# A change to a kernel

A Trainium2 kernel in Tile for eight cores. Each change is traced through the code before it is run; then its result is given, and at the end why.

## The inputs

From the reference program:

~~~python
D_MODEL = 1024
BATCH = 1
SEQ = 128
DEPTH = 2
DEC_BATCH = 1
DEC_SEQ = 128
PAST_LEN = 128
GRID_W = 64
N_MIXERS = 2
N_CONV_LAYERS = (DEPTH + 1) // 2
N_ATTN_LAYERS = DEPTH // 2
CONV_WIDTH = 31
CONV_PAD = CONV_WIDTH // 2
N_HEADS = 16
N_KV_HEADS = 4
HEAD_DIM = 64
GQA_GROUP = N_HEADS // N_KV_HEADS
ATTN_WIDTH = N_HEADS * HEAD_DIM
WINDOW = 128
BAND_BLOCK = WINDOW
ROPE_THETA = 10000.0
ROPE_PAIRS = HEAD_DIM // 4
N_EXPERTS = 64
N_EXPERT_GROUPS = 8
TOPK_GROUPS = 4
TOP_K = 8
D_EXPERT = 256
D_SHARED = 256
ROUTED_SCALE = 2.5
MOE_BLOCK = 128
NORM_EPS = 1e-6
N_ADA = 6
kernel_name = 'hybrid_conv_swa_moe_diffusion_step'
~~~

The reference program's inputs, by name, type and shape, before any split over the cores:

~~~text
x_prompt: bfloat16 [1, 128, 1024]
x_sample: bfloat16 [1, 128, 1024]
cache_k: bfloat16 [1, 1, 128, 4, 64]
cache_v: bfloat16 [1, 1, 128, 4, 64]
c: bfloat16 [1, 1024]
c_ctx: bfloat16 [1024]
ada_w: bfloat16 [2, 1024, 6144]
ada_b: bfloat16 [2, 6144]
norm_mix: bfloat16 [2, 1024]
norm_ffn: bfloat16 [2, 1024]
conv_w1: bfloat16 [1, 1024, 2048]
conv_b1: bfloat16 [1, 2048]
conv_dw: bfloat16 [1, 31, 1024]
conv_dw_b: bfloat16 [1, 1024]
conv_norm: bfloat16 [1, 1024]
conv_w2: bfloat16 [1, 1024, 1024]
conv_b2: bfloat16 [1, 1024]
attn_wqkv: bfloat16 [1, 1024, 1536]
attn_q_norm: bfloat16 [1, 64]
attn_k_norm: bfloat16 [1, 64]
attn_sink: bfloat16 [1, 16]
attn_wo: bfloat16 [1, 1024, 1024]
router_w: bfloat16 [2, 1024, 64]
router_bias: bfloat16 [2, 64]
exp_w_gate: bfloat16 [2, 64, 1024, 256]
exp_w_up: bfloat16 [2, 64, 1024, 256]
exp_w_down: bfloat16 [2, 64, 256, 1024]
sh_w_gate: bfloat16 [2, 1024, 256]
sh_w_up: bfloat16 [2, 1024, 256]
sh_w_down: bfloat16 [2, 256, 1024]
~~~

## The kernel

This version passes the check below. Lines that stand in the diff are not repeated here, as marked.

~~~python
import numpy as np
import concourse.bass as bass
from concourse import mybir
from concourse.kernels.custom_comms.mesh import tile_mesh_allgather_device, tile_mesh_alltoall_device
BF = mybir.dt.bfloat16
F32 = mybir.dt.float32
ACT = mybir.ActivationFunctionType
ALU = mybir.AluOpType
AX = mybir.AxisListType
M8 = ("core_a", "core_b", "hbm")
# ... lines 11 to 16 stand in the diff
        "ada_b": (None, M8),
        "conv_dw": (None, None, M8),
        "conv_dw_b": (None, M8),
        "cache_k": (None, None, None, ("core_a", "core_b"), None),
        "cache_v": (None, None, None, ("core_a", "core_b"), None),
        "attn_sink": (None, M8),
        "exp_w_gate": (None, M8, None, None),
        "exp_w_up": (None, M8, None, None),
        "exp_w_down": (None, M8, None, None),
        "sh_w_gate": (None, None, M8),
        "sh_w_up": (None, None, M8),
        "sh_w_down": (None, M8, None),
    }
def _rope_tables():
    inv = 10000.0 ** (-np.arange(16, dtype=np.float32) / np.float32(16))
    t = np.arange(128)
    row, col = (t // 64).astype(np.float32), (t % 64).astype(np.float32)
    out = np.zeros((128, 2, 64), np.float32)
    for i, pos in enumerate((row, col)):
        ang = pos[:, None] * inv[None, :].astype(np.float32)
        c, s = np.cos(ang), np.sin(ang)
        o = 32 * i
        out[:, 0, o:o + 16] = c
        out[:, 0, o + 16:o + 32] = c
        out[:, 1, o:o + 16] = -s
        out[:, 1, o + 16:o + 32] = s
    return out.reshape(128, 128)
class Loader:
    def __init__(self, tc, depth):
        self.tc, self.depth, self.sent = tc, depth, []
    def __call__(self, out, in_):
        d = self.tc.nc.sync.dma_start(out=out, in_=in_)
        if len(self.sent) >= self.depth:
            self.tc.add_manual_dep(
                d.ins, self.sent[-self.depth].ins.name,
                mybir.DependencyInfo(mybir.DependencyClass.Sync, mybir.DependencyReason.DATA),
                reason="load depth")
        self.sent.append(d)
# ... lines 55 to 60 stand in the diff
        tc.sbuf_pool(name="b2p", bufs=7) as b2p,
        tc.sbuf_pool(name="f4p", bufs=6) as f4p,
        tc.sbuf_pool(name="ew", bufs=8) as ewp,
# ... lines 64 to 73 stand in the diff
        def f4():
            return f4p.tile([128, 8, 129], F32, name="f4")
        def b2():
            return b2p.tile([128, 8, 128], BF, name="b2")
        def gather(out, in_):
            tile_mesh_allgather_device(tc, out, in_, "R p f -> S p R f", replica_groups=G)
        def kp(a):
            return a.rearrange("(k p) f -> p k f", p=128)
        def ew():
            return ewp.tile([128, 3, 2048], BF, name="ew")
        early = ew()[:].rearrange("p a b -> p (a b)")
# ... lines 85 to 120 stand in the diff
        def load_small(l):
            load(rw[l][:], kp(ins["router_w"][l]))
            load(shg[l][:, :, 0:32], kp(ins["sh_w_gate"][l]))
# ... lines 124 to 132 stand in the diff
                w = ew()
                for i, nm in enumerate(("exp_w_gate", "exp_w_up")):
                    d = w[:, i].rearrange("p (k f) -> p k f", k=8)
                    v = kp(ins[nm][l, e])
                    for q in range(2):
                        load(d[:, 4 * q:4 * q + 4], v[:, 4 * q:4 * q + 4])
                d = w[:, 2].rearrange("p (k f) -> p k f", k=2)
                v = kp(ins["exp_w_down"][l, e])
                for q in range(2):
# ... lines 142 to 156 stand in the diff
            load(kc[:, i], ins["cache_k"][0, 0, :, 0])
        load(vc[:], ins["cache_v"][0, 0, :, 0])
        nw = wk.tile([128, 3, 64], BF, name="nw")
        load(nw[:, 0], ins["attn_q_norm"][0].partition_broadcast(128))
        load(nw[:, 1], ins["attn_q_norm"][0].partition_broadcast(128))
        load(nw[:, 2], ins["attn_k_norm"][0].partition_broadcast(128))
        snk = wk.tile([128, 2], BF, name="snk")
        load(snk[:], ins["attn_sink"][0].partition_broadcast(128))
# ... lines 165 to 170 stand in the diff
                         pattern=[[-1, 128]], channel_multiplier=1)
        ident = cp.tile([128, 128], BF, name="ident")
        V.tensor_copy(ident[:], ident_f[:])
        one = cp.tile([128, 1], BF, name="one")
# ... lines 175 to 183 stand in the diff
        sc = cp.tile([128, 2, 16], BF, name="sc")
# ... lines 185 to 255 stand in the diff
            for s in range(2):
                for x in range(2):
                    for d in range(8):
                        T.matmul(ps[:, s], sh[:, x, d, s:s + 1].to_broadcast([128, 128]), w[:, d],
                                 start=(x == 0 and d == 0), stop=(x == 1 and d == 7))
            out = cp.tile([128, 2, n], F32, name=name)
# ... lines 262 to 288 stand in the diff
            t8 = t((128, 8), "t8")
# ... lines 290 to 303 stand in the diff
                for e in range(e4, e4 + 4):
# ... lines 305 to 348 stand in the diff
                V.tensor_tensor(hh[:], sg[:], uw[:], ALU.mult)
                return hh
            def down(e, hh):
                wd = experts[e][:, 2].rearrange("p (k f) -> p k f", k=2)
                for d in range(8):
                    for f in range(2):
                        T.matmul(acc[:, d], wd[:, f, 128 * d:128 * d + 128], hh[:, f], start=False,
# ... lines 356 to 367 stand in the diff
                sl = slice(2 * q, 2 * q + 2)
# ... lines 369 to 378 stand in the diff
            xsq = b2()
            xss = wk.tile([128, 1], F32, name=f"xss{s}")
            A_.activation(xsq[:].rearrange("p a b -> p (a b)"), xt[:, s], ACT.Square, accum_out=xss[:])
            y = f4()
            xp = bank((128, 8, 128), BF)
            for d in range(8):
# ... lines 385 to 487 stand in the diff
                    T.matmul(qp[:], src_[:, k], wq[:, k], start=(x == 0 and k == 0), stop=(x == 1 and k == 7))
            qkv = t((128, 256), "qkv")
# ... lines 490 to 503 stand in the diff
            if s == 0:
                V.tensor_tensor(h3(qkb[:, 0:192]), h3(qw[:]), ssb, ALU.mult)
            else:
                t1 = t((128, 192), "t1")
                t2 = t((128, 192), "t2")
                V.tensor_tensor(h3(t1[:]), h3(qw[:]), rope[:, 0].unsqueeze(1).to_broadcast([128, 3, 64]), ALU.mult)
                qs = qw[:].rearrange("p (h g two d) -> p h g two d", h=3, two=2, d=16)
                ts = t2[:].rearrange("p (h g two d) -> p h g two d", h=3, two=2, d=16)
                rs_ = rope[:, 1].rearrange("p (g two d) -> p g two d", two=2, d=16)
                for two in range(2):
                    for g_ in range(2):
                        V.tensor_tensor(ts[:, :, g_, two], qs[:, :, g_, 1 - two],
# ... lines 516 to 527 stand in the diff
            nm = t((128, 2), "nm")
            den = t((128, 2), "aden")
            es = t((128, 2), "es")
            p32 = f4()[:].rearrange("p a b -> p (a b)")[:, 0:2 * n].rearrange("p (a b) -> p a b", a=2)
            sp = [bank((128, n)) for hh in range(2)]
            for hh in range(2):
                rr = slice(64 * hh, 64 * hh + 64)
                T.matmul(sp[hh][:, 0:128], qkT[rr, 0], qkT[rr, 1], start=True, stop=True)
                if s == 1:
                    T.matmul(sp[hh][:, 128:256], qkT[rr, 0], kcT[rr], start=True, stop=True)
            for hh in range(2):
                V.tensor_reduce(mx[:, hh:hh + 1], sp[hh][:], AX.X, ALU.max)
            V.scalar_tensor_tensor(mx[:], mx[:], 0.125, snkf[:], ALU.mult, ALU.max)
# ... lines 541 to 550 stand in the diff
                for i in range(m):
# ... lines 552 to 557 stand in the diff
                T.matmul(op[rr], vb[:], pT[:, hh, 0], start=True, stop=(s == 0))
                if s == 1:
# ... lines 560 to 596 stand in the diff
~~~

## The check

Each version is built for the chip and then run in the instruction-level simulator with its race detector on. The run must end, and the outputs must be finite and agree with the reference within bounds. A version can fail by a data race, a semaphore race, a deadlock, NaN or inf, wrong values, a read of memory that it has not written, or a refusal by the build. The simulator fills memory that was never written with NaN and refuses most reads of bytes that still belong to an earlier tile. Tile gives a tile its slot at its first write; tiles of one tag take their slots in the order in which the code first writes them, while other ready work may be reordered; a deadlock over slots is found when the kernel is built.

## Change 1, to the kernel above

~~~diff
--- before.py
+++ after.py
@@ -11,6 +11,8 @@
 G = [list(range(8))]
 EPS = 1e-6
 NE = 8
+NPE = 21
+DEPTH = 4
 def input_shard_spec():
     return {
         "ada_w": (None, None, M8),
@@ -55,6 +57,7 @@
         return d
 def kernel(tc, ins, outs):
     nc = tc.nc
+    E = mybir.EngineType
     with (
         tc.sbuf_pool(name="const", bufs=1) as cp,
         tc.sbuf_pool(name="wk", bufs=1) as wk,
@@ -64,10 +67,12 @@
         tc.sbuf_pool(name="hp", bufs=3) as hp,
         tc.psum_pool(name="accp", bufs=2) as accp,
         tc.psum_pool(name="bank", bufs=4) as bankp,
+        tc.manual_schedule(engines={E.PE, E.DVE, E.Activation, E.Pool}),
     ):
         pid = nc.sync.partition_id()
         pidv = nc.vector.partition_id()
-        load = Loader(tc, 4)
+        pidp = nc.gpsimd.partition_id()
+        load = Loader(tc, DEPTH)
         V, A_, P_, T = nc.vector, nc.scalar, nc.gpsimd, nc.tensor
         def bank(shape=(128, 512), dt=F32):
             return bankp.tile(list(shape), dt, name="bk")
@@ -85,36 +90,38 @@
         xt = early[:, 0:2048].rearrange("p (s f) -> p s f", s=2)
         dg = early[:, 2048:2048 + 31 * 128].rearrange("p (j f) -> p j f", j=31)
         r8 = lambda a: a.rearrange("(r c) -> r c", c=128)
-        va = wk.tile([64, 128], BF, name="va")
-        vb_ = wk.tile([64, 128], BF, name="vbb")
+        va = wk.tile([32, 128], BF, name="va")
+        vb_ = wk.tile([96, 128], BF, name="vbb")
         V.memset(va[:], 0.0)
         V.memset(vb_[:], 0.0)
         aw = [ew()[:].rearrange("p a b -> p (a b)").rearrange("p (k f) -> p k f", k=8) for l in range(2)]
         awv = [kp(ins["ada_w"][l]) for l in range(2)]
-        A_.dma_start(out=va[0:8], in_=r8(ins["c_ctx"][:]))
-        A_.dma_start(out=va[8:16], in_=r8(ins["c"][0]))
-        A_.dma_start(out=xt[:, 0], in_=ins["x_prompt"][0])
-        A_.dma_start(out=xt[:, 1], in_=ins["x_sample"][0])
-        P_.dma_start(out=va[48:60], in_=ins["ada_b"].rearrange("l (r c) -> (l r) c", c=128))
-        P_.dma_start(out=va[16:32], in_=ins["norm_mix"].rearrange("l (r c) -> (l r) c", c=128))
+        sy = nc.sync
+        for q in range(4):
+            sy.dma_start(out=aw[0][:, 2 * q:2 * q + 2], in_=awv[0][:, 2 * q:2 * q + 2])
+            if q == 0:
+                A_.dma_start(out=va[0:8], in_=r8(ins["c_ctx"][:]))
+                A_.dma_start(out=va[8:16], in_=r8(ins["c"][0]))
+                A_.dma_start(out=va[16:28], in_=ins["ada_b"].rearrange("l (r c) -> (l r) c", c=128))
+        sy.dma_start(out=xt[:, 0], in_=ins["x_prompt"][0])
+        sy.dma_start(out=xt[:, 1], in_=ins["x_sample"][0])
+        P_.dma_start(out=vb_[43:59], in_=ins["norm_mix"].rearrange("l (r c) -> (l r) c", c=128))
         b1 = ins["conv_b1"][0].rearrange("(h r c) -> h r c", h=2, c=128)
-        def load_ada(l):
-            for q in range(4):
-                load(aw[l][:, 2 * q:2 * q + 2], awv[l][:, 2 * q:2 * q + 2])
-        load_ada(0)
         w1 = wk.tile([128, 8, 2, 128], BF, name="w1")
         w1v = ins["conv_w1"][0].rearrange("(k p) (h c) -> p k h c", p=128, h=2)
         for h in range(2):
             load(w1[:, :, 1 - h], w1v[:, :, 1 - h, bass.ds(pid * 128, 128)])
-        load(va[32:48], ins["norm_ffn"].rearrange("l (r c) -> (l r) c", c=128))
-        load(vb_[0:31], ins["conv_dw"][0])
-        load(vb_[31:32], ins["conv_dw_b"][:, :])
-        load(vb_[32:40], r8(ins["conv_norm"][0]))
-        load(vb_[40:41], r8(ins["conv_b2"][0])[bass.ds(pid, 1)])
-        load(vb_[41:42], b1[0, bass.ds(pid, 1)])
-        load(vb_[42:43], b1[1, bass.ds(pid, 1)])
+        P_.dma_start(out=vb_[0:31], in_=ins["conv_dw"][0])
+        P_.dma_start(out=vb_[59:75], in_=ins["norm_ffn"].rearrange("l (r c) -> (l r) c", c=128))
+        P_.dma_start(out=vb_[32:40], in_=r8(ins["conv_norm"][0]))
+        sy.dma_start(out=vb_[31:32], in_=ins["conv_dw_b"][:, :])
+        sy.dma_start(out=vb_[40:41], in_=r8(ins["conv_b2"][0])[bass.ds(pid, 1)])
+        sy.dma_start(out=vb_[41:42], in_=b1[0, bass.ds(pid, 1)])
+        sy.dma_start(out=vb_[42:43], in_=b1[1, bass.ds(pid, 1)])
         w2 = wk.tile([128, 8, 128], BF, name="w2")
         load(w2[:], kp(ins["conv_w2"][0])[:, :, bass.ds(pid * 128, 128)])
+        for q in range(4):
+            load(aw[1][:, 2 * q:2 * q + 2], awv[1][:, 2 * q:2 * q + 2])
         rw = [wk.tile([128, 8, 64], BF, name=f"rw{l}") for l in range(2)]
         shg = [wk.tile([128, 8, 64], BF, name=f"shg{l}") for l in range(2)]
         shd = [wk.tile([64, 1024], BF, name=f"shd{l}") for l in range(2)]
@@ -124,9 +131,15 @@
             load(shg[l][:, :, 32:64], kp(ins["sh_w_up"][l]))
             load(shd[l][32:64], ins["sh_w_down"][l])
         load_small(0)
+        load_small(1)
         rb = wk.tile([128, 2, 64], BF, name="rb")
         load(rb[:], ins["router_bias"][:, :].partition_broadcast(128))
-        load_ada(1)
+        wq = wk.tile([128, 8, 256], BF, name="wq")
+        wqv = kp(ins["attn_wqkv"][0])
+        load(wq[:, :, 0:128], wqv[:, :, bass.ds(pid * 128, 128)])
+        kvh = pid // 2
+        load(wq[:, :, 128:192], wqv[:, :, bass.ds(kvh * 64 + 1024, 64)])
+        load(wq[:, :, 192:256], wqv[:, :, bass.ds(kvh * 64 + 1280, 64)])
         def load_experts(l):
             res = []
             for e in range(NE):
@@ -142,15 +155,8 @@
                     load(d[:, q], v[:, q])
                 res.append(w)
             return res
-        wq = wk.tile([128, 8, 256], BF, name="wq")
-        wqv = kp(ins["attn_wqkv"][0])
-        load(wq[:, :, 0:128], wqv[:, :, bass.ds(pid * 128, 128)])
-        kvh = pid // 2
-        load(wq[:, :, 128:192], wqv[:, :, bass.ds(kvh * 64 + 1024, 64)])
-        load(wq[:, :, 192:256], wqv[:, :, bass.ds(kvh * 64 + 1280, 64)])
         wo = wk.tile([128, 8, 128], BF, name="wo")
         load(wo[:], kp(ins["attn_wo"][0])[:, :, bass.ds(pid * 128, 128)])
-        load_small(1)
         kc = wk.tile([128, 2, 64], BF, name="kc")
         vc = wk.tile([128, 64], BF, name="vc")
         for i in range(2):
@@ -165,6 +171,7 @@
         rope_d = nc.inline_tensor(_rope_tables(), name="rope_tab")
         rope = wk.tile([128, 2, 64], F32, name="rope")
         load(rope[:].rearrange("p a b -> p (a b)"), rope_d[:, :])
+        ex0 = load_experts(0)
         ident_f = cp.tile([128, 128], F32, name="ident_f")
         P_.memset(ident_f[:], 0.0)
         P_.affine_select(out=ident_f[:], in_=ident_f[:], compare_op=ALU.not_equal, fill=1.0, base=0,
@@ -175,9 +182,14 @@
         V.memset(one[:], 1.0)
         mhalf = cp.tile([128, 1], F32, name="mhalf")
         V.memset(mhalf[:], -0.5)
-        vp = bank((128, 64), BF)
-        T.transpose(vp[:], va[:], ident[0:64, 0:64])
-        vec = cp.tile([128, 64], F32, name="vec")
+        upad = [wk.tile([128, 2, 158], BF, name=f"upad{s}") for s in range(2)]
+        uf = [wk.tile([128, 158], F32, name=f"uf{s}") for s in range(2)]
+        for s in range(2):
+            V.memset(upad[s][:], 0.0)
+            V.memset(uf[s][:], 0.0)
+        vp = bank((128, 32), BF)
+        T.transpose(vp[:], va[:], ident[0:32, 0:32])
+        vec = cp.tile([128, 32], F32, name="vec")
         V.tensor_copy(vec[:], vp[:])
         sc32 = cp.tile([128, 16], F32, name="sc32")
         A_.activation(sc32[:], vec[:, 0:16], ACT.Silu)
@@ -185,71 +197,76 @@
         V.tensor_copy(sc[:, 0], sc32[:])
         V.tensor_tensor(sc[:, 1], sc32[:], sc[:, 0], ALU.subtract)
         scv = sc[:].rearrange("p x (s k) -> p k x s", s=2)
-        def ada_part(l):
+        vec2 = cp.tile([128, 96], F32, name="vec2")
+        def ada_own(l):
             ps = bank((128, 6, 4))
-            for j in range(6):
-                for k in range(8):
+            for k in range(8):
+                for j in range(6):
                     T.matmul(ps[:, j].rearrange("p (x s) -> p x s", x=2), aw[l][:, k, 128 * j:128 * j + 128], scv[:, k],
-                             start=(k == 0), stop=(k == 7))
+                             start=(k == 0 and j == 0), stop=(k == 7), skip_group_check=True)
             own = wk.tile([128, 6, 2], F32, name=f"adao{l}")
             V.tensor_tensor(own[:], ps[:, :, 0:2],
-                            vec[:, 48 + 6 * l:54 + 6 * l].unsqueeze(2).to_broadcast([128, 6, 2]), ALU.add)
+                            vec[:, 16 + 6 * l:22 + 6 * l].unsqueeze(2).to_broadcast([128, 6, 2]), ALU.add)
             V.tensor_tensor(own[:], own[:], ps[:, :, 2:4], ALU.add)
             al = cp.tile([128, 8, 12], F32, name=f"ada{l}")
             gather(al[:], own[:].rearrange("p j s -> p (j s)"))
+            return al
+        def ada_use(l, al):
             av = al[:].rearrange("p r (j s) -> p (r j) s", s=2)
             A = []
             sh = []
-            for n, (shift, scale, gcol) in enumerate(((0, 1, 16 + 8 * l), (3, 4, 32 + 8 * l))):
+            for n, (shift, scale, gcol) in enumerate(((0, 1, 43 + 8 * l), (3, 4, 59 + 8 * l))):
                 a = cp.tile([128, 8, 2], F32, name=f"A{l}{n}")
                 V.scalar_tensor_tensor(a[:], av[:, 8 * scale:8 * scale + 8], 1.0,
-                                       vec[:, gcol:gcol + 8].unsqueeze(2).to_broadcast([128, 8, 2]), ALU.add, ALU.mult)
+                                       vec2[:, gcol:gcol + 8].unsqueeze(2).to_broadcast([128, 8, 2]), ALU.add, ALU.mult)
                 A.append(a)
                 st = cp.tile([128, 2, 8, 2], BF, name=f"sh{l}{n}")
-                s_ = av[:, 8 * shift:8 * shift + 8]
-                V.tensor_copy(st[:, 0], s_)
-                V.tensor_tensor(st[:, 1], s_, st[:, 0], ALU.subtract)
                 sh.append(st)
             mine = cp.tile([128, 6, 1, 2], F32, name=f"mine{l}")
-            V.tensor_copy(mine[:], av.rearrange("p (i r) s -> p i r s", r=8)[:, :, bass.ds(pidv, 1)])
-            return av, mine[:, :, 0], A, sh
-        def rstd_of(s, ssum):
+            def rest():
+                for n, shift in enumerate((0, 3)):
+                    s_ = av[:, 8 * shift:8 * shift + 8]
+                    V.tensor_copy(sh[n][:, 0], s_)
+                    V.tensor_tensor(sh[n][:, 1], s_, sh[n][:, 0], ALU.subtract)
+                V.tensor_copy(mine[:], av.rearrange("p (i r) s -> p i r s", r=8)[:, :, bass.ds(pidv, 1)])
+            return (av, mine[:, :, 0], A, sh), rest
+        def rstd_r(s, ssum):
             r = wk.tile([128, 1], F32, name=f"rstd{s}")
             V.tensor_scalar(r[:], ssum, 1.0 / 1024.0, EPS, ALU.mult, ALU.add)
             P_.tensor_tensor(r[:], r[:], mhalf[:], ALU.pow)
+            return r
+        def gathered_r(s, full):
+            ssum = wk.tile([128, 1], F32, name=f"ssum{s}")
+            V.tensor_reduce(ssum[:], full[:, :, 128], AX.X, ALU.add)
+            return rstd_r(s, ssum[:])
+        def r_bcast(s, r):
             ps = bank((128, 128))
             T.matmul(ps[:], r[:].to_broadcast([128, 128]), ident_f[:], start=True, stop=True)
             rs = wk.tile([128, 128], F32, name=f"rs{s}")
             A_.copy(rs[:], ps[:])
-            return r, rs
-        def gathered_rstd(s, full):
-            ssum = wk.tile([128, 1], F32, name=f"ssum{s}")
-            V.tensor_reduce(ssum[:], full[:, :, 128], AX.X, ALU.add)
-            return rstd_of(s, ssum[:])
-        def exchange(s, own, sq_in=None, sq_bias=None):
+            return rs
+        def exchange(s, own):
             sq = wk.tile([128, 128], BF, name=f"sqo{s}")
-            if sq_bias is None:
-                A_.square(sq[:], own[:, 0:128])
-            else:
-                A_.activation(sq[:], sq_in, ACT.Square, bias=sq_bias)
+            A_.square(sq[:], own[:, 0:128])
+            yield 0.6
             ps = bank((128, 1))
             T.matmul(ps[:], sq[:], one[:], start=True, stop=True)
             V.tensor_copy(own[:, 128:129], ps[:])
             full = f4()
             gather(full[:], own[:])
             return full
-        def scale_A(s, full, A):
-            ya = f4()
+        def scale_split(s, full, A):
+            ya, hi, lo = f4(), b2(), b2()
             for q in range(4):
                 sl = slice(2 * q, 2 * q + 2)
                 V.tensor_tensor(ya[:, sl, 0:128], full[:, sl, 0:128], A[:, sl, s:s + 1].to_broadcast([128, 2, 128]), ALU.mult)
-            return ya
-        def split(src):
-            hi, lo = b2(), b2()
-            for q in range(4):
+                A_.copy(hi[:, sl], ya[:, sl, 0:128])
+                if q < 2:
+                    P_.tensor_tensor(lo[:, sl], ya[:, sl, 0:128], hi[:, sl], ALU.subtract)
+                yield 0
+            for q in range(2, 4):
                 sl = slice(2 * q, 2 * q + 2)
-                A_.copy(hi[:, sl], src[:, sl, 0:128])
-                V.tensor_tensor(lo[:, sl], src[:, sl, 0:128], hi[:, sl], ALU.subtract)
+                V.tensor_tensor(lo[:, sl], ya[:, sl, 0:128], hi[:, sl], ALU.subtract)
             return hi, lo
         def bcast_shift(sh, w, n, name):
             ps = bank((128, 2, n))
@@ -262,27 +279,53 @@
             V.tensor_copy(out[:], ps[:])
             return out
         rwf = [wk.tile([128, 8, 64], F32, name=f"rwf{l}") for l in range(2)]
-        def router(l, s, ya, r, shrw):
+        def moe_pre(l, s, ada, full, shrw):
+            av, mine, A, sh = ada
             def t(shape, name):
                 return wk.tile(list(shape), F32, name=f"{name}{s}")
+            r = gathered_r(s, full)
+            ya = f4()
+            for q in range(4):
+                sl = slice(2 * q, 2 * q + 2)
+                V.tensor_tensor(ya[:, sl, 0:128], full[:, sl, 0:128], A[1][:, sl, s:s + 1].to_broadcast([128, 2, 128]), ALU.mult)
+            yield 0.8
+            rs = r_bcast(s, r)
+            yield 0.4
             lg = bank((128, 64))
             for d in range(8):
                 T.matmul(lg[:], ya[:, d, 0:128], rwf[l][:, d], start=(d == 0), stop=(d == 7))
             th = t((128, 64), "th")
             V.scalar_tensor_tensor(th[:], lg[:], r[:], shrw[:, s], ALU.mult, ALU.add)
             A_.activation(th[:], th[:], ACT.Tanh, scale=0.5)
+            yield 0
+            h = b2()
+            yr = f4()
+            def hpart(qs):
+                for q in qs:
+                    sl = slice(2 * q, 2 * q + 2)
+                    V.tensor_mul(yr[:, sl, 0:128], ya[:, sl, 0:128], rs[:].unsqueeze(1).to_broadcast([128, 2, 128]))
+                    for d in range(2 * q, 2 * q + 2):
+                        A_.activation(h[:, d], yr[:, d, 0:128], ACT.Identity, bias=av[:, 24 + d, s:s + 1])
+            hpart((0,))
             scr = t((128, 64), "scr")
             V.tensor_scalar(scr[:], th[:], 0.5, 0.5, ALU.mult, ALU.add)
             ch = t((128, 64), "ch")
             V.tensor_tensor(ch[:], scr[:], rb[:, l], ALU.add)
+            yield 0
+            hpart((1,))
             m8 = t((128, 8, 8), "m8")
             chg = ch[:].rearrange("p (g e) -> p g e", e=8)
             for q in range(8):
                 V.max(m8[:, q], chg[:, q])
+            yield 0
+            hpart((2,))
             gs = t((128, 8), "gs")
             V.tensor_tensor(gs[:], m8[:, :, 0], m8[:, :, 1], ALU.add)
+            yield 0
+            hpart((3,))
             g8 = t((128, 8), "g8")
             V.max(g8[:], gs[:])
+            yield 0
             gm = t((128, 8), "gm")
             V.tensor_scalar(gm[:], gs[:], g8[:, 3:4], -1e30, ALU.is_lt, ALU.mult)
             V.tensor_tensor(chg, chg, gm[:].unsqueeze(2).to_broadcast([128, 8, 8]), ALU.add)
@@ -290,14 +333,17 @@
             W = t((128, 64), "W")
             den = t((128, 1), "den")
             V.max(t8[:], ch[:])
+            yield 0
             V.scalar_tensor_tensor(W[:], ch[:], t8[:, 7:8], scr[:], ALU.is_ge, ALU.mult, accum_out=den[:])
             rd = t((128, 1), "rd")
             V.reciprocal(rd[:], den[:])
+            yield 0
             wo_ = t((128, 8), "wown")
-            V.tensor_scalar(wo_[:], W[:, bass.ds(pidv * 8, 8)], rd[:], 2.5, ALU.mult, ALU.mult)
+            V.tensor_scalar(wo_[:], W[:, bass.ds(pidv * 8, 8)], rd[:], 1.25, ALU.mult, ALU.mult)
             whl = wk.tile([128, 2, 8], BF, name=f"whl{s}")
             V.tensor_copy(whl[:, 0], wo_[:])
             V.tensor_tensor(whl[:, 1], wo_[:], whl[:, 0], ALU.subtract)
+            yield 1.0
             wb = f4()
             for e4 in range(0, 8, 4):
                 bp = bank((128, 4, 128))
@@ -305,44 +351,36 @@
                     for x in range(2):
                         T.matmul(bp[:, e - e4], whl[:, x, e:e + 1].to_broadcast([128, 128]), ident[:], start=(x == 0), stop=(x == 1))
                 A_.copy(wb[:, e4:e4 + 4, 0:128], bp[:])
-            return wb
-        def moe_pre(l, s, ada, full, shrw):
-            av, mine, A, sh = ada
-            r, rs = gathered_rstd(s, full)
-            ya = scale_A(s, full, A[1])
-            wb = router(l, s, ya, r, shrw)
-            h = b2()
-            for q in range(4):
-                sl = slice(2 * q, 2 * q + 2)
-                V.tensor_mul(ya[:, sl, 0:128], ya[:, sl, 0:128], rs[:].unsqueeze(1).to_broadcast([128, 2, 128]))
-                if q % 2:
-                    V.tensor_tensor(h[:, sl], ya[:, sl, 0:128], av[:, 24 + 2 * q:26 + 2 * q, s:s + 1].to_broadcast([128, 2, 128]), ALU.add)
-                else:
-                    for d in range(2 * q, 2 * q + 2):
-                        A_.activation(h[:, d], ya[:, d, 0:128], ACT.Identity, bias=av[:, 24 + d, s:s + 1])
+            yield 0
             return h, wb
-        def moe_dense(l, s, h, wb, experts):
+        def moe_dense(l, s, h, wb, experts, accs):
             acc = accp.tile([128, 8, 128], F32, name="acc")
+            accs.append(acc)
             sp = bank((64, 128))
             for d in range(8):
                 T.matmul(sp[:], shg[l][:, d], h[:, d], start=(d == 0), stop=(d == 7))
-            sh_s = wk.tile([64, 128], F32, name=f"sh_s{s}")
-            A_.activation(sh_s[32:64], sp[0:32], ACT.Silu)
+            sh_s = wk.tile([64, 2, 128], F32, name=f"sh_s{s}")
+            A_.activation(sh_s[32:64, 0], sp[0:32], ACT.Tanh, scale=0.5)
+            A_.mul(sh_s[32:64, 1], sp[0:32], 0.5)
             sh_h = wk.tile([64, 128], BF, name=f"sh_h{s}")
-            V.tensor_tensor(sh_h[32:64], sp[32:64], sh_s[32:64], ALU.mult)
-            for d in range(8):
-                T.matmul(acc[:, d], shd[l][32:64, 128 * d:128 * d + 128], sh_h[32:64], start=(d % 4 == 0), stop=False,
-                         skip_group_check=True)
-            def gate_up(e):
-                w = experts[e]
+            V.scalar_tensor_tensor(sh_s[32:64, 0], sh_s[32:64, 0], 1.0, sh_s[32:64, 1], ALU.add, ALU.mult)
+            V.tensor_tensor(sh_h[32:64], sp[32:64], sh_s[32:64, 0], ALU.mult)
+            yield
+            def gate(e):
                 gu = bank((128, 4, 128))
-                for i in range(2):
-                    ww = w[:, i].rearrange("p (k f) -> p k f", k=8)
-                    for f in range(2):
-                        for k in range(8):
-                            T.matmul(gu[:, 2 * i + f], ww[:, k, 128 * f:128 * f + 128], h[:, k], start=(k == 0), stop=(k == 7))
+                ww = experts[e][:, 0].rearrange("p (k f) -> p k f", k=8)
+                for f in range(2):
+                    for k in range(8):
+                        T.matmul(gu[:, f], ww[:, k, 128 * f:128 * f + 128], h[:, k], start=(k == 0), stop=(k == 7))
                 sg = hp.tile([128, 2, 128], F32, name="sg")
-                A_.activation(sg[:], gu[:, 0:2], ACT.Silu)
+                A_.activation(sg[:], gu[:, 0:2], ACT.Tanh, scale=0.5)
+                return gu, sg
+            def up(e, gu, sg):
+                ww = experts[e][:, 1].rearrange("p (k f) -> p k f", k=8)
+                for f in range(2):
+                    for k in range(8):
+                        T.matmul(gu[:, 2 + f], ww[:, k, 128 * f:128 * f + 128], h[:, k], start=(k == 0), stop=(k == 7))
+                V.scalar_tensor_tensor(sg[:], sg[:], 1.0, gu[:, 0:2], ALU.add, ALU.mult)
                 uw = hp.tile([128, 2, 128], F32, name="uw")
                 V.tensor_tensor(uw[:], gu[:, 2:4], wb[:, e:e + 1, 0:128].to_broadcast([128, 2, 128]), ALU.mult)
                 hh = hp.tile([128, 2, 128], BF, name="hh")
@@ -356,12 +394,20 @@
                                  stop=(e == NE - 1 and f == 1), skip_group_check=True)
             prev = None
             for e in range(NE):
-                hh = gate_up(e)
+                gu, sg = gate(e)
+                yield
+                hh = up(e, gu, sg)
+                if e == 0:
+                    for d in range(8):
+                        T.matmul(acc[:, d], shd[l][32:64, 128 * d:128 * d + 128], sh_h[32:64], start=(d % 4 == 0), stop=False,
+                                 skip_group_check=True)
+                yield
                 if prev is not None:
                     down(e - 1, prev)
+                    yield
                 prev = hh
             down(NE - 1, prev)
-            return acc
+            yield
         def moe_post(s, acc, mine, own):
             pt = b2()
             for q in range(4):
@@ -369,10 +415,12 @@
                 (A_.copy if q % 2 else V.tensor_copy)(pt[:, sl], acc[:, sl])
             rx = b2()
             tile_mesh_alltoall_device(tc, rx[:], pt[:], replica_groups=G)
+            yield 5.5
             rp = bank((128, 128))
             for q in range(8):
                 T.matmul(rp[:], ident[:], rx[:, q], start=(q == 0), stop=(q == 7))
             V.scalar_tensor_tensor(own[:, 0:128], rp[:], mine[:, 5, s:s + 1], own[:, 0:128], ALU.mult, ALU.add)
+        al0 = ada_own(0)
         own = [cp.tile([128, 129], F32, name=f"own{s}") for s in range(2)]
         y0, rr0 = [], []
         for s in range(2):
@@ -385,103 +433,126 @@
                 T.transpose(xp[:, d], xt[:, s, 128 * d:128 * d + 128], ident[:])
             V.tensor_copy(y[:, 0:4, 0:128], xp[:, 0:4])
             A_.copy(y[:, 4:8, 0:128], xp[:, 4:8])
-            rr0.append(rstd_of(s, xss[:]))
+            rr0.append(rstd_r(s, xss[:]))
             y0.append(y)
-        ada0 = ada_part(0)
+        vp2 = bank((128, 96), BF)
+        T.transpose(vp2[:], vb_[:], ident[0:96, 0:96])
+        V.tensor_copy(vec2[:], vp2[:])
+        rs0 = [r_bcast(s, rr0[s]) for s in range(2)]
+        for j in range(NPE):
+            if j % 3 == 2:
+                A_.activation(dg[:, j], ident[:], ACT.Copy, scale=vec2[:, j:j + 1])
+            else:
+                V.tensor_scalar(dg[:, j], ident[:], vec2[:, j:j + 1], None, ALU.mult)
+        ada0, rest0 = ada_use(0, al0)
         av0, mine0, A0, sh0 = ada0
-        vp2 = bank((128, 64), BF)
-        T.transpose(vp2[:], vb_[:], ident[0:64, 0:64])
-        vec2 = cp.tile([128, 64], F32, name="vec2")
-        V.tensor_copy(vec2[:], vp2[:])
+        cb = wk.tile([128, 2, 2], F32, name="cb")
         for s in range(2):
-            V.tensor_copy(own[s][:, 0:128].unsqueeze(1), y0[s][:, bass.ds(pidv, 1), 0:128])
-        hl = [None, None]
-        bp = bank((128, 2, 4))
-        for half in range(2):
-            for k in range(8):
-                T.matmul(bp[:, half].rearrange("p (x s) -> p x s", x=2), w1[:, k, half], sh0[0][:, :, k],
-                         start=(k == 0), stop=(k == 7))
-        cb = wk.tile([128, 2, 2], F32, name="cb")
-        upad = [wk.tile([128, 2, 158], BF, name=f"upad{s}") for s in range(2)]
-        for s in range(2):
-            P_.memset(upad[s][:], 0.0)
-        dwas = []
-        for s in range(2):
-            r, rs = rr0[s]
-            hi, lo = split(scale_A(s, y0[s], A0[0]))
-            if s == 0:
-                V.tensor_tensor(cb[:], bp[:, :, 0:2], vec2[:, 41:43].unsqueeze(2).to_broadcast([128, 2, 2]), ALU.add)
-                V.tensor_tensor(cb[:], cb[:], bp[:, :, 2:4], ALU.add)
-                V.tensor_scalar(cb[:, 1], cb[:, 1], 0.5, None, ALU.mult)
-            up_ = bank((128, 2, 128))
-            for half in (1, 0):
-                for x, src_ in enumerate((hi, lo)):
-                    for k in range(8):
-                        T.matmul(up_[:, half], w1[:, k, half], src_[:, k], start=(x == 0 and k == 0), stop=(x == 1 and k == 7))
-            gt = wk.tile([128, 2, 128], F32, name=f"gt{s}")
-            V.tensor_tensor(gt[:, 1], up_[:, 1], rs[:], ALU.mult)
-            A_.activation(gt[:, 1], gt[:, 1], ACT.Tanh, bias=cb[:, 1, s:s + 1], scale=0.5)
-            V.tensor_tensor(gt[:, 0], up_[:, 0], rs[:], ALU.mult)
-            V.tensor_scalar(gt[:, 1], gt[:, 1], 0.5, 0.5, ALU.mult, ALU.add)
-            V.scalar_tensor_tensor(gt[:, 0], gt[:, 0], cb[:, 0, s:s + 1], gt[:, 1], ALU.add, ALU.mult)
-            V.tensor_copy(upad[s][:, 0, 15:143], gt[:, 0])
-            V.tensor_tensor(upad[s][:, 1, 15:143], gt[:, 0], upad[s][:, 0, 15:143], ALU.subtract)
-            if s == 0:
-                for j in range(31):
-                    if j % 3 == 2:
-                        A_.activation(dg[:, j], ident[:], ACT.Copy, scale=vec2[:, j:j + 1])
-                    else:
-                        V.tensor_scalar(dg[:, j], ident[:], vec2[:, j:j + 1], None, ALU.mult)
-            cps = bank((128, 128))
-            for x in range(2):
-                for j in range(31):
-                    T.matmul(cps[:], dg[:, j], upad[s][:, x, j:j + 128], start=(x == 0 and j == 0), stop=(x == 1 and j == 30))
-            dwo = wk.tile([128, 129], F32, name=f"dwo{s}")
-            V.tensor_scalar(dwo[:, 0:128], cps[:], vec2[:, 31:32], None, ALU.add)
-            dwas.append(exchange(s, dwo, cps[:], vec2[:, 31:32]))
+            P_.tensor_copy(own[s][:, 0:128].unsqueeze(1), y0[s][:, bass.ds(pidp, 1), 0:128])
         def mix_residual(s, mine, mp):
             V.scalar_tensor_tensor(own[s][:, 0:128], mp[:], mine[:, 2, s:s + 1], own[s][:, 0:128], ALU.mult, ALU.add)
         gb = wk.tile([128, 2], F32, name="gb")
-        V.tensor_scalar(gb[:], mine0[:, 2], vec2[:, 40:41], None, ALU.mult)
-        fulls = []
-        for s in range(2):
-            dwa = dwas[s]
-            r, rs = gathered_rstd(s, dwa)
-            V.tensor_scalar(own[s][:, 0:128], own[s][:, 0:128], gb[:, s:s + 1], None, ALU.add)
-            sv = f4()
+        side = {}
+        def conv_layer(s):
+            hi, lo = yield from scale_split(s, y0[s], A0[0])
+            yield 0
+            up_ = [bank((128, 128)) for half in range(2)]
+            def part(src_, x, half, ks):
+                for k in ks:
+                    T.matmul(up_[half][:], w1[:, k, half], src_[:, k], start=(x == 0 and k == 0), stop=(x == 1 and k == 7))
+            part(hi, 0, 1, range(8))
+            part(hi, 0, 0, range(8))
+            part(lo, 1, 1, range(8))
+            part(lo, 1, 0, range(8))
+            if s == 0:
+                rest0()
+                bp = bank((128, 2, 4))
+                for half in range(2):
+                    for k in range(8):
+                        T.matmul(bp[:, half].rearrange("p (x s) -> p x s", x=2), w1[:, k, half], sh0[0][:, :, k],
+                                 start=(k == 0), stop=(k == 7))
+                V.tensor_tensor(cb[:], bp[:, :, 0:2], vec2[:, 41:43].unsqueeze(2).to_broadcast([128, 2, 2]), ALU.add)
+                V.tensor_tensor(cb[:], cb[:], bp[:, :, 2:4], ALU.add)
+                V.tensor_scalar(cb[:], cb[:], 0.5, None, ALU.mult)
+            yield 0
+            gt = wk.tile([128, 2, 128], F32, name=f"gt{s}")
+            V.tensor_tensor(gt[:, 1], up_[1][:], rs0[s][:], ALU.mult)
+            A_.activation(gt[:, 1], gt[:, 1], ACT.Tanh, bias=cb[:, 1, s:s + 1], scale=0.5)
+            V.scalar_tensor_tensor(gt[:, 0], up_[0][:], 0.5, rs0[s][:], ALU.mult, ALU.mult)
+            V.tensor_scalar(gt[:, 0], gt[:, 0], cb[:, 0, s:s + 1], None, ALU.add)
+            yield 0
+            u = uf[s][:, 15:143]
+            V.scalar_tensor_tensor(u, gt[:, 1], 1.0, gt[:, 0], ALU.add, ALU.mult)
+            V.tensor_copy(upad[s][:, 0, 15:143], u)
+            V.tensor_tensor(upad[s][:, 1, 15:143], u, upad[s][:, 0, 15:143], ALU.subtract)
+            cps = bank((128, 128))
+            for x in range(2):
+                for j in range(NPE):
+                    T.matmul(cps[:], dg[:, j], upad[s][:, x, j:j + 128], start=(x == 0 and j == 0), stop=(x == 1 and j == NPE - 1))
+            yield 0
+            dwo = wk.tile([128, 129], F32, name=f"dwo{s}")
+            dc = wk.tile([128, 128], F32, name=f"dc{s}")
+            V.tensor_scalar(dc[:], uf[s][:, NPE:NPE + 128], vec2[:, NPE:NPE + 1], vec2[:, 31:32], ALU.mult, ALU.add)
+            for j in range(NPE + 1, 31):
+                V.scalar_tensor_tensor(dc[:], uf[s][:, j:j + 128], vec2[:, j:j + 1], dc[:], ALU.mult, ALU.add)
+            V.tensor_tensor(dwo[:, 0:128], cps[:], dc[:], ALU.add)
+            yield 0
+            dwa = yield from exchange(s, dwo)
+            if s == 1:
+                V.tensor_scalar(gb[:], mine0[:, 2], vec2[:, 40:41], None, ALU.mult)
+                for s_ in range(2):
+                    V.tensor_scalar(own[s_][:, 0:128], own[s_][:, 0:128], gb[:, s_:s_ + 1], None, ALU.add)
+                side["al1"] = ada_own(1)
+                for l in range(2):
+                    (A_.copy if l else V.tensor_copy)(rwf[l][:], rw[l][:])
+                side["shrw0"] = bcast_shift(sh0[1], rw[0], 64, "shrw0")
+            yield 0
+            r = gathered_r(s, dwa)
+            yield 0
+            rs = r_bcast(s, r)
+            yield 0
+            sv, hi, lo = f4(), b2(), b2()
             for q in range(4):
                 sl = slice(2 * q, 2 * q + 2)
                 V.tensor_mul(sv[:, sl, 0:128], dwa[:, sl, 0:128], rs[:].unsqueeze(1).to_broadcast([128, 2, 128]))
                 for d in range(2 * q, 2 * q + 2):
                     A_.activation(sv[:, d, 0:128], sv[:, d, 0:128], ACT.Silu, scale=vec2[:, 32 + d:33 + d])
-            hi, lo = split(sv)
+                yield 0
+                (A_.copy if q % 2 else V.tensor_copy)(hi[:, sl], sv[:, sl, 0:128])
+                (P_ if q % 2 == 0 else V).tensor_tensor(lo[:, sl], sv[:, sl, 0:128], hi[:, sl], ALU.subtract)
+            yield 0
             mp = bank((128, 128))
             for x, src_ in enumerate((hi, lo)):
                 for k in range(8):
                     T.matmul(mp[:], w2[:, k], src_[:, k], start=(x == 0 and k == 0), stop=(x == 1 and k == 7))
+            yield 0
             mix_residual(s, mine0, mp)
-            fulls.append(exchange(s, own[s]))
-        ex0 = load_experts(0)
-        for l in range(2):
-            P_.tensor_copy(rwf[l][:], rw[l][:])
-        shrw0 = bcast_shift(sh0[1], rw[0], 64, "shrw0")
-        pre = [moe_pre(0, s, ada0, fulls[s], shrw0) for s in range(2)]
-        ada1 = ada_part(1)
-        av1, mine1, A1, sh1 = ada1
-        shq = bcast_shift(sh1[0], wq, 256, "shq")
-        shrw1 = bcast_shift(sh1[1], rw[1], 64, "shrw1")
-        snkf = wk.tile([128, 2], F32, name="snkf")
-        V.tensor_copy(snkf[:], snk[:])
-        kcT = wk.tile([128, 128], F32, name="kcT")
-        tc_ = bank((128, 128), BF)
-        T.transpose(tc_[:], kc[:].rearrange("p a d -> p (a d)"), ident[:])
-        V.tensor_copy(kcT[:], tc_[:])
-        nwf = nw[:].rearrange("p h d -> p (h d)")
+            full = yield from exchange(s, own[s])
+            if s == 1:
+                ada1, rest1 = ada_use(1, side["al1"])
+                rest1()
+                side["ada1"] = ada1
+                side["shq"] = bcast_shift(ada1[3][0], wq, 256, "shq")
+                side["shrw1"] = bcast_shift(ada1[3][1], rw[1], 64, "shrw1")
+                snkf = wk.tile([128, 2], F32, name="snkf")
+                V.tensor_copy(snkf[:], snk[:])
+                kcT = wk.tile([128, 128], F32, name="kcT")
+                tc_ = bank((128, 128), BF)
+                T.transpose(tc_[:], kc[:].rearrange("p a d -> p (a d)"), ident[:])
+                V.tensor_copy(kcT[:], tc_[:])
+                side["snkf"], side["kcT"] = snkf, kcT
+            yield 0
+            return (yield from moe_pre(0, s, ada0, full, side["shrw0"]))
         def attention(s, full):
+            mine1, A1, shq, snkf, kcT = side["ada1"][1], side["ada1"][2], side["shq"], side["snkf"], side["kcT"]
+            nwf = nw[:].rearrange("p h d -> p (h d)")
             def t(shape, name, dt=F32):
-                return wk.tile(list(shape), dt, name=f"{name}{s}")
-            r, rs = gathered_rstd(s, full)
-            hi, lo = split(scale_A(s, full, A1[0]))
+                big = {"pb": [128, 2, 256], "pT": [128, 2, 2, 128], "oo": [128, 256]}.get(name, list(shape))
+                ap = wk.tile(big, dt, name=f"at_{name}")
+                return ap[tuple(slice(0, d) for d in shape)]
+            r = gathered_r(s, full)
+            hi, lo = yield from scale_split(s, full, A1[0])
+            yield 0.8
             qp = bank((128, 256))
             for x, src_ in enumerate((hi, lo)):
                 for k in range(8):
@@ -490,14 +561,14 @@
             V.scalar_tensor_tensor(qkv[:], qp[:], r[:], shq[:, s], ALU.mult, ALU.add)
             sq = t((128, 192), "asq")
             A_.square(sq[:], qkv[:, 0:192])
+            qw = t((128, 192), "qw")
+            V.tensor_tensor(qw[:], qkv[:, 0:192], nwf, ALU.mult)
             ss = t((128, 3), "ass")
             V.tensor_reduce(ss[:], sq[:].rearrange("p (h d) -> p h d", h=3), AX.X, ALU.add)
             V.tensor_scalar(ss[:], ss[:], 1.0 / 64.0, EPS, ALU.mult, ALU.add)
             P_.tensor_tensor(ss[:], ss[:], mhalf[:].to_broadcast([128, 3]), ALU.pow)
             vb = t((128, 64), "vb", BF)
-            V.tensor_copy(vb[:], qkv[:, 192:256])
-            qw = t((128, 192), "qw")
-            V.tensor_tensor(qw[:], qkv[:, 0:192], nwf, ALU.mult)
+            A_.copy(vb[:], qkv[:, 192:256])
             qkb = t((128, 256), "qkb")
             ssb = ss[:].unsqueeze(2).to_broadcast([128, 3, 64])
             h3 = lambda a: a.rearrange("p (h d) -> p h d", h=3)
@@ -516,12 +587,14 @@
                                         rs_[:, g_, two].unsqueeze(1).to_broadcast([128, 3, 16]), ALU.mult)
                 V.tensor_tensor(t1[:], t1[:], t2[:], ALU.add)
                 V.tensor_tensor(h3(qkb[:, 0:192]), h3(t1[:]), ssb, ALU.mult)
-            V.tensor_copy(qkb[:, 192:256], qkb[:, 128:192])
+            A_.copy(qkb[:, 192:256], qkb[:, 128:192])
+            yield 3.5
             qkT = t((128, 2, 128), "qkT")
             tp = bank((128, 2, 128))
             for i in range(2):
                 T.transpose(tp[:, i], qkb[:, 128 * i:128 * i + 128], ident_f[:])
             V.tensor_copy(qkT[:], tp[:])
+            yield 0.7
             n = 128 * (s + 1)
             pb = t((128, 2, n), "pb", BF)
             mx = t((128, 2), "mx")
@@ -541,10 +614,12 @@
             V.tensor_scalar(nm[:], mx[:], -1.0, None, ALU.mult)
             for hh in range(2):
                 A_.activation(p32[:, hh], sp[hh][:], ACT.Exp, bias=nm[:, hh:hh + 1], scale=0.125, accum_out=den[:, hh:hh + 1])
+            for hh in range(2):
                 A_.activation(es[:, hh:hh + 1], snkf[:, hh:hh + 1], ACT.Exp, bias=nm[:, hh:hh + 1])
             V.tensor_tensor(es[:], es[:], den[:], ALU.add)
             V.reciprocal(es[:], es[:])
             V.tensor_tensor(pb[:], p32, es[:].unsqueeze(2).to_broadcast([128, 2, n]), ALU.mult)
+            yield 4.0
             m = s + 1
             pT_ps = bank((128, 2, m, 128), BF)
             for hh in range(2):
@@ -552,6 +627,7 @@
                     T.transpose(pT_ps[:, hh, i], pb[:, hh, 128 * i:128 * i + 128], ident[:])
             pT = t((128, 2, m, 128), "pT", BF)
             V.tensor_copy(pT[:], pT_ps[:])
+            yield 0.7
             op = bank((128, 128))
             for hh in range(2):
                 rr = slice(64 * hh, 64 * hh + 64)
@@ -560,37 +636,71 @@
                     T.matmul(op[rr], vc[:], pT[:, hh, 1], start=False, stop=True)
             w = 256 if s == 0 else 128
             oo = t((128, w), "oo", BF)
+            if s == 0:
+                A_.copy(oo[:, 128:192], qkb[:, 128:192])
+                A_.copy(oo[:, 192:256], vb[:])
             V.tensor_copy(oo[:, 0:128], op[:])
-            if s == 0:
-                P_.tensor_copy(oo[:, 128:192], qkb[:, 128:192])
-                P_.tensor_copy(oo[:, 192:256], vb[:])
             oa = t((128, 8, w), "oa", BF) if s == 0 else b2()
             gather(oa[:], oo[:])
+            yield 4.5
             if s == 0:
-                nc.sync.dma_start(out=outs[2][0, 0], in_=oa[:, 0:8:2, 128:192])
-                nc.sync.dma_start(out=outs[3][0, 0], in_=oa[:, 0:8:2, 192:256])
+                side["oa"] = oa
             mp = bank((128, 128))
             for k in range(8):
                 T.matmul(mp[:], wo[:, k], oa[:, k, 0:128], start=(k == 0), stop=(k == 7))
             mix_residual(s, mine1, mp)
-            return exchange(s, own[s])
-        def output(s):
+            return (yield from exchange(s, own[s]))
+        def chain(s, acc):
+            yield from moe_post(s, acc, mine0, own[s])
+            full = yield from exchange(s, own[s])
+            yield 4.5
+            full = yield from attention(s, full)
+            yield 4.5
+            return (yield from moe_pre(1, s, side["ada1"], full, side["shrw1"]))
+        def final(s, acc):
+            yield from moe_post(s, acc, side["ada1"][1], own[s])
+            yield 0.5
             tp = bank((128, 128))
             T.transpose(tp[:], own[s][:, 0:128], ident_f[:])
             ob = wk.tile([128, 128], BF, name=f"ob{s}")
             V.tensor_copy(ob[:], tp[:])
             oall = b2()
             gather(oall[:], ob[:])
-            (nc.sync if s else nc.scalar).dma_start(out=outs[s][0], in_=oall[:].rearrange("p r f -> p (r f)"))
-        pre1 = []
-        for s in range(2):
-            acc = moe_dense(0, s, *pre[s], ex0)
-            moe_post(s, acc, mine0, own[s])
-            full = exchange(s, own[s])
-            full = attention(s, full)
-            pre1.append(moe_pre(1, s, ada1, full, shrw1))
+            nc.sync.dma_start(out=outs[s][0], in_=oall[:].rearrange("p r f -> p (r f)"))
+        def pair(a, b):
+            res, live = [None, None], [a, b]
+            while live[0] or live[1]:
+                for i in range(2):
+                    if live[i]:
+                        try:
+                            next(live[i])
+                        except StopIteration as ex:
+                            res[i], live[i] = ex.value, None
+            return res
+        def drain(gen):
+            for _ in gen:
+                pass
+        def overlap(main, filler, unit=0.85):
+            budget = 0.0
+            while True:
+                try:
+                    budget += next(main) or 0.0
+                except StopIteration as ex:
+                    drain(filler)
+                    return ex.value
+                while budget >= unit:
+                    budget -= unit
+                    next(filler, None)
+                budget = max(budget, 0.0)
+        pre0 = pair(conv_layer(0), conv_layer(1))
+        acc0, acc1 = [], []
+        drain(moe_dense(0, 0, *pre0[0], ex0, acc0))
+        pre1 = [None, None]
+        pre1[0] = overlap(chain(0, acc0[0]), moe_dense(0, 1, *pre0[1], ex0, acc0))
         ex1 = load_experts(1)
-        for s in range(2):
-            acc = moe_dense(1, s, *pre1[s], ex1)
-            moe_post(s, acc, mine1, own[s])
-            output(s)
+        pre1[1] = overlap(chain(1, acc0[1]), moe_dense(1, 0, *pre1[0], ex1, acc1))
+        overlap(final(0, acc1[0]), moe_dense(1, 1, *pre1[1], ex1, acc1))
+        oa = side["oa"]
+        nc.sync.dma_start(out=outs[2][0, 0], in_=oa[:, 0:8:2, 128:192])
+        nc.sync.dma_start(out=outs[3][0, 0], in_=oa[:, 0:8:2, 192:256])
+        drain(final(1, acc1[1]))
~~~

### Trace

1. Hunks in order.
 - Constants NPE=21, DEPTH=4; `manual_schedule` on PE, DVE, Activation, Pool; `pidp`.
 - Vectors: `va` 32 rows, `vb_` 96 rows, loads moved to `sy`/`P_`; `aw[1]`, `wq` and `load_small(1)` move earlier, `ex0` moves before the conv layer.
 - `upad` memset moves to DVE; new `uf`, `vec2` [128,96].
 - `ada_part` becomes `ada_own`/`ada_use`/`rest`; one start per bank.
 - `rstd_r`, `r_bcast`, `exchange`, `scale_split`: split up, several now generators.
 - `moe_pre` gains `yr`; factor 1.25; SiLU through Tanh in `moe_dense`; shared-expert matmuls later.
 - Conv layer: 21 taps on PE, 10 on DVE (`uf`, `dc`).
 - Attention tiles share tags `at_*` over both s; output DMAs of `oa` move to the end.
 - `pair`, `overlap`, `drain` fix the interleaving.

2. Vector rows. `va`: 0:8 c_ctx, 8:16 c, 16:28 ada_b (6144/8 = 768 = 6 rows of 128, two layers = 12). The readers take `vec[:, 16 + 6 * l:22 + 6 * l]`, that is 16:22 and 22:28. `vb_`: 0:31 dw, 31 bias, 32:40 norm, 40, 41, 42, 43:59 norm_mix, 59:75 norm_ffn, and zeros to 96 from the memset. The readers use 43+8l and 59+8l, ending at 59 and 75. The transpose uses `ident[0:96, 0:96]` into [128,96]. Every row has a writer and columns agree.

3. `ada_own` flags: `start=(k == 0 and j == 0)`, k outer. Does j=1 at k=0 add to stale data? The first matmul clears has_written over the whole 2 KiB bank in the quadrants it writes, and a matmul without the flag overwrites where the bit is clear (the Trainium skill's PSUM page). So j=1..5 at k=0 overwrite, and k=1..7 add. Six groups of 4 columns are disjoint. The old form restarted after each whole group; the new one starts once and is right for its loop order.

4. Conv split. PE takes taps j=0..20 from `upad`. DVE starts `dc` with `uf[s][:, 21:149]` times vec2[:,21] plus the bias in column 31, then j=22..30, the last window 30:158 of 158 columns. All 31 taps appear once. `uf` is zeroed over the whole tile and then 15:143 is filled, so the borders are zero. `dwo = cps + dc` holds the bias once, and `exchange` now squares it directly. Values hold.

5. GLU and SiLU scaling. `cb` is wholly halved; gt0 = 0.5·up·rs + 0.5·b; u = (tanh+1)·gt0, which is a·sigmoid. Shared expert: (tanh(x/2)+1)·(0.5x) = silu. Routed: (tanh+1)·g = 2·silu, and the weight went from 2.5 to 1.25. All three agree. Each DVE operation here takes at most one PSUM tensor: `gu[:, 0:2]` with `sg`, `gu[:, 2:4]` with `wb`, `sp[32:64]` with `sh_s`. The two SBUF inputs `sh_s[32:64, 0]` and `[32:64, 1]` start in one quadrant. Pool's new operations touch only SBUF.

6. Accumulator `acc`: does moving the `shd` matmuls break the flags? They run after `up(0)`, with start at d=0 and d=4, the two banks. `down(0)` comes only at e=1, after `gate(1)` and `up(1)`. So the starts precede every add.

7. `gu`: ACT reads `gu[:, 0:2]` while PE then writes `gu[:, 2 + f]` in the same bank. Is that a collision? Tile orders same-bank pairs of two engines. The later start flag clears bits, not data, so DVE still reads the gate values. Closed, at the cost of a wait.

8. PSUM slots under the fixed order. The bank tag has 4 slots and `acc` takes 2×2 banks: 8 in all. In `pair`, the scale_split yields are four, so both generators reach `up_` on trip 6. Generator 0 takes two banks plus `bp` (3); `bp` is read by the two `cb` adds before its yield. Generator 1 takes two more: 2+2 = 4 once `bp` is free. Does that release depend on PE work issued later? The `cb` adds need `bp` only, which PE writes before generator 1's matmuls. On trip 7 both pairs are consumed by `gt`. Trip 8 holds two `cps`. Trip 11 holds short-lived ones. Exactly four, no cycle.

9. Overlap: the filler may pause holding one `gu`; the chain holds at most `sp[0]`, `sp[1]` inside one step and nothing over a yield except none in moe_pre (lg, bp are read before their yields). Maximum 3 of 4. Could the held `gu` block later tiles as in a ring? Slots come from a free pool, so later tiles use the others.

10. f4 (6) and b2 (7). Pair: y0, y1, ya0, ya1 = 4; dwa×2 + sv×2 = 4; full×2 + ya×2 = 4; ya×2 + yr×2 = 4; then wb×2. b2: hi, lo for two = 4. Overlap 1: wb1 plus full, ya or ya, yr, wb: at most 4; b2 holds h1 plus at most pt, rx, hi, lo, h. Overlap 2 adds `oa` from b2, still at most 7. `hp` with 3 for each tag: hh of e−1 and e, one sg and one uw. `accp`: acc0[1] is first written while acc0[0] may be live (2); acc1[0]'s first write follows the PE-ordered work that needed acc0[0], long read by then; acc1[1] follows moe_post of acc0[1]. No overflow.

11. Tags with one slot. `at_*` tiles: chain(0) ends before chain(1) begins, so each s=0 tile's last access precedes the s=1 write. `oa` is the exception, read at the end, but only s=0 allocates `at_oa`. `rs{s}`: the first is last read on trip 7, the next is written on trip 13. `side["shrw0"]`, `al1`, `ada1` are set by generator 1 in steps that come before any reader resumes. `acc0[1]`, `acc1[0]` and `acc1[1]` exist because `drain(filler)` or the filler's first steps ran before they are indexed.

12. ew: 8 slots. aw0, early, aw1 and ex0[0..4] fill them; ex0[5..7] wait for aw0, early and aw1. Does the SP queue stall something those releases need? aw0, aw1, w1, w2 and the vectors are issued before ex0 in the code, and SP is not in the manual set, so other ready SP work may pass a load that has no slot. The Loader's dependence points only backwards four loads. What the mesh helpers issue on which queue is not printed. ex1 follows the overlap that drains the last reader of ex0.

13. Space. Attention tags: per-s tiles, about 10368 + 8576 bytes, become 12928 bytes. New: uf 1264, dc 1024, sh_s growth 1024. The total falls by roughly 2.7 KB; the pools' `bufs` are unchanged.

14. The sliced `oo` for s=1 is [128,128] of a 256-wide row handed to `gather`. All 128 columns are written by `V.tensor_copy(oo[:, 0:128], op[:])`; the row stride is an ordinary DMA pattern. The helper's body is left out.

15. Forecast. No fault was found in flags, scales, indices or slots. The riskiest new access is generator 1's second `up_` bank, closed by the `cb` adds that read `bp` before that yield. What remains is the unseen behaviour of the mesh helpers under a manual order. The change is expected to pass.

Verdict before the run: it passes the check (chance of passing: 79 in 100).

### Result

The version passed the check.

## Why change 1 passed

A near version read memory that it had not written, or went out of bounds:

~~~text
concourse.bass_interp.WorkerFailure: Worker process crashed during simulation: 1 (exit code 1), 2 (exit code 1), 3 (exit code 1), 4 (exit code 1), 5 (exit code 1), 6 (exit code 1), 7 (exit code 1), 8 (exit code 1)
Worker 1 raised RuntimeError: Attempt to read data for sbuf tensor own0_339 (id: 51) accessed memory that's uninitialized
(The other workers' errors are in this exception's `raised`, and on stderr.)
~~~

From that version to this one:

~~~diff
--- before.py
+++ after.py
@@ -72,4 +72,5 @@
         pid = nc.sync.partition_id()
         pidv = nc.vector.partition_id()
+        pidp = nc.gpsimd.partition_id()
         load = Loader(tc, DEPTH)
         V, A_, P_, T = nc.vector, nc.scalar, nc.gpsimd, nc.tensor
@@ -447,4 +448,6 @@
         av0, mine0, A0, sh0 = ada0
         cb = wk.tile([128, 2, 2], F32, name="cb")
+        for s in range(2):
+            P_.tensor_copy(own[s][:, 0:128].unsqueeze(1), y0[s][:, bass.ds(pidp, 1), 0:128])
         def mix_residual(s, mine, mp):
             V.scalar_tensor_tensor(own[s][:, 0:128], mp[:], mine[:, 2, s:s + 1], own[s][:, 0:128], ALU.mult, ALU.add)
~~~

The easiest place to break was the seed of `own[s]`. The change deletes the DVE line `V.tensor_copy(own[s][:, 0:128].unsqueeze(1), y0[s][:, bass.ds(pidv, 1), 0:128])`, while later lines still update `own` in place. The first is in `conv_layer(1)`, right after its first `exchange`: `V.tensor_scalar(own[s_][:, 0:128], own[s_][:, 0:128], gb[:, s_:s_ + 1], None, ALU.add)`, starting at `s_ = 0`.

The replacement is `P_.tensor_copy(own[s][:, 0:128].unsqueeze(1), y0[s][:, bass.ds(pidp, 1), 0:128])`, with `pidp = nc.gpsimd.partition_id()`, an index held on the engine that uses it. It stands before `pair(conv_layer(0), conv_layer(1))`, writes all 128 columns that are read, and has SBUF on both sides; the Trainium skill's PSUM page bars GpSimd only from PSUM. Column 128 is written by `exchange` before the gather. Tile orders Pool's write before DVE's read.

The near version lacks exactly the `pidp` line and this loop. Its message names `own0_339` as uninitialized. The message does not name the reading instruction; likely it is that `V.tensor_scalar` at `s_ = 0`. The deciding rule, that unwritten memory may as a rule not be read, comes from the check's description and the message. Before the change, the deleted DVE copy supplied the seed.

The trace in hindsight. The forecast was right. Recounted: trips 6, 7, 8 and 13, the 31 taps, the fall of roughly 2.7 KB (the few-byte attention tiles left out) and the `gu` bank of 2048 bytes agree with the code.

The trace has a gap: step 1 lists `pidp` but no step follows it to the `own` seed, the place where the near version failed. Step 15 calls the second `up_` bank the riskiest access instead.

Steps 12 and 14 rest on mesh helper bodies left out. The pass settles, for the simulator, the slot doubts of steps 8 to 12 and the helper doubt of step 15; a chip was not run.

To carry over. When a change deletes the copy that seeds a tile updated in place, look for the replacement write, and check its engine, its index register and its place before the first read-modify-write.
